# A change to a kernel

A Trainium2 kernel in raw Bass. Each change is traced through the code before it is run; then its result is given, and at the end why.

## The inputs

From the reference program:

~~~python
D_MODEL = 1024
BATCH = 1
SEQ = 1024
DEPTH = 1
DEC_BATCH = 8
DEC_SEQ = 8
PAST_LEN = 4096
PAGE_SIZE = 128
N_HEADS = 8
HEAD_DIM = 64
N_KV_HEADS = 2
GROUP = N_HEADS // N_KV_HEADS
ATTN_DIM = N_HEADS * HEAD_DIM
KV_DIM = N_KV_HEADS * HEAD_DIM
N_IDX_HEADS = 4
IDX_DIM = 64
TOPK_MAX = 256
CONV_DIM = D_MODEL - ATTN_DIM
CONV_WIDTH = 3
MIX_DIM = ATTN_DIM + CONV_DIM
D_FF = 2816
PLE_DIM = 256
ROPE_THETA = 10000.0
RMS_EPS = 1e-6
Q_BLOCK = 128
_SPLITS = (ATTN_DIM, KV_DIM, KV_DIM, N_IDX_HEADS * IDX_DIM, IDX_DIM, N_IDX_HEADS, CONV_DIM, CONV_DIM, CONV_DIM)
PROJ_DIM = ATTN_DIM + 2 * KV_DIM + N_IDX_HEADS * IDX_DIM + IDX_DIM + N_IDX_HEADS + 3 * CONV_DIM
kernel_name = 'hybrid_dsa_shortconv_macaron_step'
_drawn_inputs = setup_inputs
def setup_inputs(seed: int = 0) -> dict:
    key = jax.random.key(seed)
    ks = jax.random.split(key, 32)
    f32 = jnp.float32
    n_pages = PAST_LEN // PAGE_SIZE
    n_pool = (DEC_BATCH * n_pages * 5) // 4
    def nrm(k, shape, scale):
        return jax.random.normal(k, shape, f32) * scale
    def gain(k, shape):
        return 1.0 + 0.05 * jax.random.normal(k, shape, f32)
    page_table = jax.random.permutation(ks[0], n_pool)[:DEC_BATCH * n_pages].reshape(DEC_BATCH, n_pages).astype(jnp.int32)
    return {
        'x_prompt': nrm(ks[1], (BATCH, SEQ, D_MODEL), 1.0),
        'x_sample': nrm(ks[2], (DEC_BATCH, DEC_SEQ, D_MODEL), 1.0),
        'cache_k': nrm(ks[3], (DEPTH, n_pool, PAGE_SIZE, N_KV_HEADS, HEAD_DIM), 1.0),
        'cache_v': nrm(ks[4], (DEPTH, n_pool, PAGE_SIZE, N_KV_HEADS, HEAD_DIM), 1.0),
        'cache_idx_k': nrm(ks[5], (DEPTH, n_pool, PAGE_SIZE, IDX_DIM), 1.0),
        'state_conv': nrm(ks[6], (DEPTH, DEC_BATCH, CONV_WIDTH - 1, CONV_DIM), 1.0),
        'page_table': page_table,
        'p_prompt': nrm(ks[7], (DEPTH, BATCH, SEQ, PLE_DIM), 1.0),
        'p_sample': nrm(ks[8], (DEPTH, DEC_BATCH, DEC_SEQ, PLE_DIM), 1.0),
        'g_ffn1': gain(ks[9], (DEPTH, D_MODEL)),
        'w1_gate': nrm(ks[10], (DEPTH, D_MODEL, D_FF), D_MODEL ** -0.5),
        'w1_up': nrm(ks[11], (DEPTH, D_MODEL, D_FF), D_MODEL ** -0.5),
        'w1_down': nrm(ks[12], (DEPTH, D_FF, D_MODEL), D_FF ** -0.5),
        'g_mix': gain(ks[13], (DEPTH, D_MODEL)),
        'w_in': nrm(ks[14], (DEPTH, D_MODEL, PROJ_DIM), D_MODEL ** -0.5),
        'conv_w': nrm(ks[15], (DEPTH, CONV_WIDTH, CONV_DIM), CONV_WIDTH ** -0.5),
        'w_out': nrm(ks[16], (DEPTH, MIX_DIM, D_MODEL), MIX_DIM ** -0.5),
        'g_ffn2': gain(ks[17], (DEPTH, D_MODEL)),
        'w2_gate': nrm(ks[18], (DEPTH, D_MODEL, D_FF), D_MODEL ** -0.5),
        'w2_up': nrm(ks[19], (DEPTH, D_MODEL, D_FF), D_MODEL ** -0.5),
        'w2_down': nrm(ks[20], (DEPTH, D_FF, D_MODEL), D_FF ** -0.5),
        'g_ple': gain(ks[21], (DEPTH, D_MODEL)),
        'w_ple_gate': nrm(ks[22], (DEPTH, D_MODEL, D_MODEL), D_MODEL ** -0.5),
        'w_ple_proj': nrm(ks[23], (DEPTH, PLE_DIM, D_MODEL), PLE_DIM ** -0.5),
        'g_final': gain(ks[24], (D_MODEL,)),
    }
def setup_inputs(seed=0):
    import zlib
    import numpy as np
    out = dict(_drawn_inputs(seed))
    spreads = {}
    factors = {'g_ffn2': 3.735, 'g_ple': 7.362}
    for name, (base, spread) in spreads.items():
        noise = np.random.default_rng([zlib.crc32(name.encode()), seed]).standard_normal(out[name].shape)
        drawn = base * np.exp(spread * noise) if base else spread * noise
        out[name] = __import__('jax').numpy.asarray(drawn.astype(out[name].dtype))
    for name, factor in factors.items():
        out[name] = (out[name] * factor).astype(out[name].dtype)
    return out
~~~

## The kernel

This version passes the check below. Parts that the changes do not touch are left out, as marked.

~~~python
import numpy as np
import concourse.bass as bass
from concourse import mybir
from contextlib import ExitStack
f32, f32r, bf16, i32 = mybir.dt.float32, mybir.dt.float32r, mybir.dt.bfloat16, mybir.dt.int32
fp16 = mybir.dt.float16
ALU, ACT, AX = mybir.AluOpType, mybir.ActivationFunctionType, mybir.AxisListType
D, FF = 1024, 2816
SEQ, NB, DT = 1024, 8, 8
NS = NB * DT
T = SEQ + NS
KT, FT = D // 128, FF // 128
# ... lines 13 to 16 left out
TOPK = 256
HALF = PAST // 2
HW = HALF + DT
NEG = -3.0e38
OFF = -float(2 ** 100)
WIDTH = (576, 512)
BASE = (0, 576)
CHUNKS = ((0, 1), (2,))
CH = ((0, 288), (288, 288), (0, 512))
GROUP = (0, 0, 1)
BLOCKS = ((0, 1, 2, 3), (4, 5, 6, 7))
# ... lines 28 to 31 left out
T_IK, T_K, T_Q, T_V, T_CONV = 2, 3, 4, 8, 9
RING, PROD = 4, 3
K_RING, V_RING = 4, 8
DVE_LO = {4: 1, 7: 4}
POOL_LO = [kt for kt in range(KT) if kt not in DVE_LO.values()]
SEARCH = {"A": (2, 3), "B1": (4, 5), "B2": (6, 7)}
EARLY = 20
# ... lines 39 to 55 left out
def weave(main, groups, first=0, last=None):
# ... lines 57 to 66 left out
class Plan:
# ... lines 68 to 116 left out
    def out_proj(self, g):
        out = []
        for m in range(N_OUT):
            w = self.weight("ring", N_IN + m)
            for c in CHUNKS[g]:
                out += self.product("out", w, c, m) + [("sq", 2, c, m)]
        return out
    def embeds(self, g, rows):
        out = []
        for m in rows:
            w = self.weight("ring", N_IN + N_OUT + m)
            for c in CHUNKS[g]:
# ... lines 129 to 135 stand in the diff
        groups = []
        for s in range(len(units) + 2):
            now, one, two = [units[i] if 0 <= i < len(units) else None for i in (s, s - 1, s - 2)]
# ... lines 139 to 146 stand in the diff
    def samples(self):
        logits, slot, at = [], {}, {}
        for ch in range(16):
            for i in range(5 if ch % 4 == 3 else 4):
                slot["kq", ch, i] = len(logits)
                logits.append((ch, i))
        piece = lambda k: ("kq", *divmod(k, 4))
        put = lambda s, e: at.setdefault(s, []).append(e)
        for ch in range(16):
            n = 5 if ch % 4 == 3 else 4
            end = slot["kq", ch, n - 1]
            for i in range(n):
# ... lines 159 to 171 stand in the diff
            if k >= V_RING:
                s = max(s, slot[("vp", *divmod(k - V_RING, 4))])
            put(s, (5, ("kl", k)))
        groups = [[("kl", k)] for k in range(K_RING)] + [[("ks", 0, 0)]]
        for s in range(max(at) + 1):
            groups.append([e for rank, e in sorted(at.get(s, []), key=lambda a: a[0])])
        return groups
    def order(self):
        squares = lambda k, c: [[("sq", k, c, m)] for m in range(KT)]
        flat = lambda groups: [e for g in groups for e in g]
        ev = [("begin",)] + flat(squares(0, 0)) + [("weights",)] + self.norm(0, 0) + flat(squares(0, 1)) + self.norm(0, 1)
        first = self.two_chunks(0, range(FT))
        first = weave(first, [[("ga", i)] for i in range(NB * PAGES // 2)], 1, 140)
        ev += weave(first, squares(0, 2) + [[("sums", 0, 2)]], 20, 120)
        ev += self.down(0, PAIRS - 1, 0, 1)
        last = self.down(0, PAIRS - 1, 1, 1)
# ... lines 188 to 195 stand in the diff
        side += [[("bt", "A", j)] for j in range(27, 32)]
        side += [[("spread", 0, 2)] + [("scale", 0, 2, m) for m in range(4)], [("room", "A"), ("bties", 2)],
                 [("scale", 0, 2, m) for m in range(4, KT)], [("bties", 3)], [("vtr", 0)]]
        side += [[("st", j)] for j in range(8)]
        ev += weave(first, side, 13, None)
# ... lines 201 to 212 left out
        side = [[("iw", 1)]] + [[("isc", b, h, i) for i in range(len(idx_pieces(b)))] for b in BLOCKS[1] for h in range(4)]
# ... lines 214 to 217 left out
        side = [[("bt", "B1", j)] for j in range(EARLY, 32)] + [[("room", "B1")]] + [[("bties", b)] for b in SEARCH["B1"]]
# ... lines 219 to 226 left out
        side = squares(3, 0) + self.norm(3, 0, True) + squares(3, 1) + self.norm(3, 1, True) + [[("pe", 0)], [("pe", 1)]]
# ... lines 228 to 233 left out
        end = len(first) - 4
# ... lines 235 to 266 left out
    def n(self, kind, *key):
        return self.count[kind][key]
    def total(self, kind):
        return len(self.count.get(kind, ()))
    def number(self):
        self.ordered = {}
        def add(kind, *key):
            table = self.count.setdefault(kind, {})
            assert key not in table, (kind, key)
            table[key] = len(table) + 1
        for e in self.events:
            kind = e[0]
            if self.ends(e):
                name, w, c, key = self.products[e[1]]
                if name == "gate":
                    add("unit", *key, c)
                elif name == "in":
                    t, = key
# ... lines 285 to 292 stand in the diff
                        add(("in_act", "in_dve", "in_dve")[conv_part(t)[1]], e[1])
                        if conv_part(t)[1] == 2:
                            add("conv", conv_part(t)[0], c)
                elif name in ("out", "pg", "pj"):
                    add(name, *key, c)
            elif kind == "d":
# ... lines 299 to 318 left out
def program(nc, t_in, t_out, x_spill, idx_flat):
# ... lines 320 to 324 left out
    with ctx:
# ... lines 326 to 329 left out
        XA, XNA, XB, XNB, H, P, FREE = 63488, 81920, 118784, 135168, 167936, 180736, 197120
        ones = at("ones", [128, 128], f32, 0)
        ident = at("ident", [128, 2, 128], f32, 512)
# ... lines 333 to 338 left out
        iw = at("iw", [128, 9, 4], f32, 4416)
        bits = at("bits", [128, 32], i32, 4576)
        wgt = at("wgt", [128, 2, 128], f32, 4704)
        dg = at("dg", [128, 2, 128], f32, 4704)
        rstd = at("rstd", [128, 3, 2, 4], f32, 5728)
        small, small_i = at("small", [128, 64], f32, 5824), at("small_i", [128, 9], i32, 6080)
        carry = small[:, 0:8].rearrange("p (a b) -> p a b", b=2)
        mxr, nb, rs, ri = [small[:, 8 + 2 * j:10 + 2 * j] for j in range(4)]
        mx2, cnt, reached, room = small[:, 24:28].rearrange("p (a b) -> p a b", b=2), small[:, 28:36], small[:, 36:38], small[:, 38:40]
        s_reached, s_other, eps = small[:, 40:41], small[:, 41:42], small[:, 42:43]
        smx = small[:, 43:53].rearrange("p (a b) -> p a b", b=5)
# ... lines 350 to 356 stand in the diff
        lo = {("w", s): at(f"w_lo{s}", [128, KT, 128], f32r, 22528 + 4096 * s) for s in range(RING)}
        hi.update({("d", s): at(f"d_hi{s}", [128, KT, 128], f32r, 47104 + 4096 * s) for s in range(2)})
        lo.update({("d", s): at(f"d_lo{s}", [128, KT, 128], f32r, 55296 + 4096 * s) for s in range(2)})
        tb = [at(f"tb{i}", [128, WIDTH[0]], f32, 47104 + 2304 * i) for i in range(4)]
        rope = [at(f"rope{g}", [128, 2, WIDTH[g]], f32, 56320) for g in range(2)]
        x = [at("xa", [128, KT, WIDTH[0]], f32, XA), at("xb", [128, KT, WIDTH[1]], f32, XB)]
# ... lines 363 to 370 left out
        sq = [at(f"sq{s}", [128, 512], f32, FREE + 2048 * s) for s in range(3)]
        ssq = [at("ssq_a", [128, WIDTH[0]], f32, FREE + 6144), at("ssq_b", [128, WIDTH[1]], f32, FREE + 8448)]
# ... lines 373 to 432 left out
        ps = ctx.enter_context(nc.psum_tensor("ps", [128, 8, 512], f32))
# ... lines 434 to 437 left out
        own = lambda c: slice(CH[c][0], CH[c][0] + CH[c][1])
# ... lines 439 to 446 left out
        sq_done, ssq_done, sums_done, rms_done, recip_done = sem("sq_done"), sem("ssq_done"), sem("sums_done"), sem("rms_done"), sem("recip_done")
# ... lines 448 to 451 left out
        in_act, in_dve, rope_mul, rope_done = sem("in_act"), sem("in_dve"), sem("rope_mul"), sem("rope_done")
# ... lines 453 to 460 left out
        qk_done, smax_done, max_step, nb_done, exp_done, ri_done, dg_done = sem("qk_done"), sem("smax_done"), sem("max_step"), sem("nb_done"), sem("exp_done"), sem("ri_done"), sem("dg_done")
        tr_done, pt_done, pv_done, inv_done, o_done = sem("tr_done"), sem("pt_done"), sem("pv_done"), sem("inv_done"), sem("o_done")
# ... lines 463 to 470 left out
        def wait(eng, s, v):
            if v > 0:
                eng.wait_ge(s, v)
        def x_final(eng, k, c, m):
            if k == 0:
                eng.wait_ge(x_loaded[c][m // 4], 16)
            elif k in (1, 3):
                eng.wait_ge(acc_done, n("down", k // 2, PAIRS - 1, c, m))
            elif k == 2:
# ... lines 480 to 485 stand in the diff
            return slice(64 * (u % 2), 64 * (u % 2) + 64), u // 2
        unit_no = lambda b, r: 8 * b + r
        block = ctx.enter_context(nc.Block())
        @block.sync
        def _(sp):
# ... lines 491 to 504 left out
            def begin():
                dma(x[0][:, 0:4, own(0)], t_in["x_in"][:, 0:4, 0:CH[0][1]]).then_inc(x_loaded[0][0], 16)
                dma(consts[:, :], t_in["consts"]).then_inc(consts_loaded, 16)
                dma(ident[:, :, :], t_in["ident_tri"]).then_inc(consts_loaded, 16)
                load(0)
                load(1)
                dma(x[0][:, 0:4, own(1)], t_in["x_in"][:, 0:4, CH[1][0]:WIDTH[0]]).then_inc(x_loaded[1][0], 16)
# ... lines 512 to 560 left out
            def kv_load(k):
# ... lines 562 to 570 left out
                for b in range(2):
                    for r in range(2):
                        kt, vt, page = k_tile(k) + 2 * b + r, v_tile(k) + 2 * b + r, numbers[4 * (k % 4) + 2 * b + r]
# ... lines 574 to 580 left out
            def embed(g):
# ... lines 582 to 599 left out
        def _(pool):
# ... lines 601 to 609 left out
            def scale(k, c, m):
# ... lines 611 to 648 left out
            def keys(ch, i):
# ... lines 650 to 653 left out
            def mix(g):
                pool.wait_ge(mix_hi, 2 * g + 1)
                g_.tensor_tensor(xn_lo[g][:, 4:8, :], convf[g][:, :, :], xn_hi[g][:, 4:8, :].bitcast(f32), ALU.subtract).then_inc(mixc_ready, 1)
            def embed(g):
# ... lines 658 to 667 left out
        def _(act):
            A = nc.scalar.activation
            def begin():
                act.dma_start(x[0][:, 4:8, own(0)], t_in["x_in"][:, 4:8, 0:CH[0][1]]).then_inc(x_loaded[0][1], 16)
                act.dma_start(x[0][:, 4:8, own(1)], t_in["x_in"][:, 4:8, CH[1][0]:WIDTH[0]]).then_inc(x_loaded[1][1], 16)
                for dst, src in ((ptab[:, :], "page_table"), (conv_st[:, :, :, :], "conv_state"), (wgt[:, :, :], "wgt_sel"),
                                 (bits[:, :], "bits"), (sel_raw[:, :, :], "sel")):
                    act.dma_start(dst, t_in[src]).then_inc(rest_loaded, 16)
                for j in range(2):
                    act.dma_start(x[1][:, 4 * j:4 * j + 4, :], t_in["x_in"][:, 4 * j:4 * j + 4, BASE[1]:T]).then_inc(x_loaded[2][j], 16)
            def split(l):
# ... lines 679 to 683 left out
                elif name[0] == "d":
                    f, g, pair = name[1:4]
                    if pair:
                        act.wait_ge(down_done, n("down", f, pair - 1, CHUNKS[g][-1], KT - 1))
                    elif (f, g) != (0, 0):
                        act.wait_ge(down_done, n("down", *((f, PAIRS - 1, 1) if g else (f - 1, PAIRS - 1, 2)), KT - 1))
                    if pair == 0 and (f, g) in ((0, 1), (1, 0)):
                        side = 0 if f == 0 else 1
                        act.wait_ge(conv_done, n("conv", 3, CHUNKS[side][-1]))
                        act.wait_ge(k_stored, 16 * (side + 1))
                        act.wait_ge(k_ready, CHUNKS[side][-1] + 1)
# ... lines 695 to 708 stand in the diff
                A(sq[(k_ - 1) % 3][:, 0:CH[c][1]], x[g][:, m, own(c)], ACT.Square).then_inc(sq_done, 1)
            def sums(k, c):
                if (k, c) == (0, 2):
                    act.wait_ge(rest_loaded, 80)
                    A(sel[:, :, :].rearrange("p (a b) m -> p a (b m)", a=2), sel_raw[:, :, :], ACT.Copy).then_inc(sel_ready, 1)
                act.wait_ge(sums_done, n("sums", k, c))
                act.wait_ge(memset_done, 1)
                q = len(starts(CH[c][1]))
                A(rstd[:, c, 0, 0:q], ps[:, 7, 0:q], ACT.Sqrt, bias=eps[:, :], scale=1.0 / D).then_inc(rms_done, 1)
            def scale(k, c, m):
                if k < 4:
                    g = GROUP[c]
                    act.wait_ge(xnf_done, n("scale", k, c, m))
                    A(xn_hi[g][:, m, own(c)], xnf[g][:, m, own(c)], ACT.Copy).then_inc(xn_hi_done, 1)
            def product(pn, half):
# ... lines 724 to 727 left out
                if kind == "gate":
# ... lines 729 to 733 left out
                    A(silu[g][:, own(c)], z, ACT.Silu).then_inc(silu_done, 1)
                elif kind == "up":
# ... lines 736 to 738 left out
                    A(h_hi[g][h_at(c, j % 2)], z, ACT.Copy).then_inc(hhi_done, 1)
# ... lines 740 to 747 left out
            def projected(pn, t, c, g, z):
                o, k = CH[c]
                if t < T_V:
                    act.wait_ge(prod_done, pn + 1)
                    zt, swp = (tb[0], tb[1]) if t % 2 == 0 else (tb[2], tb[3])
# ... lines 753 to 779 left out
            def index_logits(b, h, i):
# ... lines 781 to 784 left out
                A(rl[group(b)][:, q % 2, 0:k], ps[:, 3 + q % 2, 0:k], ACT.Relu).then_inc(idx_relu, 1)
            def sample_logits(kc):
                k = 512 if kc < 8 else DT
                for gr in range(2):
                    act.wait_ge(si_mm, 2 * kc + gr + 1)
                    if gr == 0:
                        wait(act, si_w, kc - 1)
                    A(R[kc % 2][:, gr, 0:k], ps[:, (3, 5)[kc % 2] + gr, 0:k], ACT.Relu).then_inc(si_relu, 1)
            def sample_scores(kc):
                act.wait_ge(si_w, kc + 1)
                if kc == 0:
                    act.wait_ge(xnf_done, n("scale", 1, 1, KT - 1))
                half, o, k = (kc // 4, (kc % 4) * 512, 512) if kc < 8 else (1, HALF, DT)
                A(S0[64 * half:64 * half + 64, o:o + k], ps[64 * half:64 * half + 64, 7, 0:k], ACT.Copy).then_inc(si_evac, 1)
            def values(g):
                act.wait_ge(v_t, g + 1)
                A(V[:, 4 * g:4 * g + 4, :].rearrange("p a b -> p (a b)"), ps[:, 5, :], ACT.Copy).then_inc(v_copied, 1)
                if g == 0:
                    A(vn[:, :], ps[0:NS, 6, 0:128], ACT.Copy).then_inc(v_copied, 1)
            def queries(b):
                g = group(b)
                act.wait_ge(prod_done, last_in[g] + 1)
                act.wait_ge(rope_done, n("rope", T_V - 1, CHUNKS[g][-1]))
                if b - 2 in BLOCKS[g]:
                    act.wait_ge(qk_done, n("qk", b - 2, 7, len(qk_pieces(b - 2)) - 1))
                A(qb_hi[g][b % 2][:, :, :], attn[g][:, :, lcol(b):lcol(b) + 128], ACT.Copy).then_inc(q_hi_done, 1)
            def logits(b, r, i):
# ... lines 812 to 814 left out
                u, k = n("pv", b, r), 128 * (b + 1)
                act.wait_ge(nb_done, u)
                A(Sx[g][s][:, 0:k], Sx[g][s][:, 0:k], ACT.Exp, bias=nb[:, s:s + 1], scale=0.125, accum_out=rs[:, s:s + 1]).then_inc(exp_done, 1)
# ... lines 818 to 823 stand in the diff
            def keys(ch, i):
                k = n("ks", ch, i)
                s = (k - 1) % K_RING
# ... lines 827 to 829 left out
                else:
                    act.wait_ge(s_mm, n("kq", *divmod(k - 3, 4)))
                A(K_hi[(k - 1) % 2][:, :, :], kv_k[s], ACT.Copy).then_inc(K_hi_done, 1)
            def weights(ch):
# ... lines 834 to 836 left out
                A(Sa[ch % 2][:, 0:m], Sa[ch % 2][:, 0:m], ACT.Exp, bias=s_nb[:, p % 2, cc:cc + 1], scale=0.125, accum_out=s_l[:, p % 2, cc:cc + 1]).then_inc(s_exp, 1)
            def sample_transposed(ch, i):
                k = n("vt", ch, i)
                act.wait_ge(s_tr, k)
                wait(act, s_pv, k - 2)
                s = (k - 1) % 2
                if i < 4:
                    A(PTs[s][:, :, :].rearrange("p a b -> p (a b)"), ps[:, 6, 256 * s:256 * s + 256], ACT.Copy).then_inc(s_pt, 1)
                else:
                    A(PTs[s][0:NS, 0, :], ps[0:NS, 6, 256 * s:256 * s + 128], ACT.Copy).then_inc(s_pt, 1)
            def shares(p):
                act.wait_ge(s_lowest, p + 1)
                A(s_w[:, :], s_nb[:, p % 2, :], ACT.Exp, bias=s_low[:, :], scale=-1.0).then_inc(s_weight, 1)
            def mix(g):
# ... lines 851 to 854 left out
                A(xn_hi[g][:, 4:8, :], convf[g][:, :, :], ACT.Copy).then_inc(mix_hi, 1)
                A(xn_hi[g][:, 0:4, :], attn[g][:, :, :], ACT.Copy).then_inc(mix_hi, 1)
            def embed(g):
                act.wait_ge(pe_loaded[g], 32)
                for kt in range(2):
# ... lines 860 to 866 stand in the diff
        @block.vector
        def _(dve):
            v = nc.vector
# ... lines 870 to 876 left out
            def square(k, c, m):
                if m == 0:
                    return
                g, q = GROUP[c], n("ssq", k, c, m)
# ... lines 881 to 887 stand in the diff
                v.reciprocal(rstd[:, c, 1, 0:q], rstd[:, c, 0, 0:q]).then_inc(recip_done, 1)
            def spread(k, c):
                q = len(starts(CH[c][1]))
                dve.wait_ge(recip_done, n("sums", k, c))
                wait(dve, spread_done, n("spread", k, c) - 1)
                for j in range(q):
                    last = v.tensor_scalar(diag_of(k, c)[:, j, :], ident[:, 0, :], rstd[:, c, 1, j:j + 1], None, ALU.mult)
                last.then_inc(diag_done, 1)
            def scale(k, c, m):
                g = GROUP[c]
                dve.wait_ge(spread_done, n("spread", k, c))
                v.scalar_tensor_tensor(out=xnf[g][:, m, own(c)], in0=x[g][:, m, own(c)], scalar=gain(k, m),
                                       in1=ps[:, 6, 0:CH[c][1]], op0=ALU.mult, op1=ALU.mult).then_inc(xnf_done, 1)
                if k < 4 and m in DVE_LO:
                    kt = DVE_LO[m]
                    dve.wait_ge(xn_hi_done, n("xn_hi", k, c, kt))
                    v.tensor_tensor(xn_lo[g][:, kt, own(c)], xnf[g][:, kt, own(c)], xn_hi[g][:, kt, own(c)].bitcast(f32), ALU.subtract).then_inc(xn_dve, 1)
            def product(pn, half):
# ... lines 906 to 909 left out
                if kind == "up":
# ... lines 911 to 914 left out
                    v.tensor_tensor(z, silu[g][:, own(c)], z, ALU.mult).then_inc(hmul_done, 1)
                    dve.wait_ge(hhi_done, u)
                    v.tensor_tensor(h_lo[g][h_at(c, j % 2)], z, h_hi[g][h_at(c, j % 2)].bitcast(f32), ALU.subtract).then_inc(h_ready, 1)
                elif kind == "out":
# ... lines 919 to 921 left out
                    v.tensor_tensor(x[g][:, m, own(c)], z, x[g][:, m, own(c)], ALU.add).then_inc(wo_added, 1)
                elif kind == "pj":
# ... lines 924 to 926 left out
                    v.tensor_tensor(z, silu[g][:, own(c)], z, ALU.mult).then_inc(pmul_done, 1)
                    dve.wait_ge(pmul_done, n("pj", m, c))
                    v.tensor_tensor(x[g][:, m, own(c)], z, x[g][:, m, own(c)], ALU.add).then_inc(ple_done, 1)
# ... lines 930 to 934 left out
            def rotate(pn, t, c, g, z):
                zt, zs = (tb[0], tb[1]) if t % 2 == 0 else (tb[2], tb[3])
                cos, sin = rope[g][:, 0, own(c)], rope[g][:, 1, own(c)]
                o, k = CH[c]
# ... lines 939 to 941 left out
                    dve.wait_ge(k_ready, CHUNKS[g][-1] + 1)
                    dve.wait_ge(k_stored, 16 * (g + 1))
                if t == T_Q:
# ... lines 945 to 951 stand in the diff
                if t == T_IK:
                    first, at_ = FIRST[c], PPOS[c]
                    if c == 0:
                        v.tensor_tensor(ik_s[:, :], zt[:, 0:NS], zs[:, 0:NS], ALU.add)
# ... lines 956 to 962 stand in the diff
                    return
                if part == 2:
                    dve.wait_ge(prod_done, pn + 1)
                    dve.wait_ge(conv_summed, 4 * g + j + 1)
                    v.tensor_tensor(convf[g][:, j, own(c)], z, y[:, own(c)], ALU.mult).then_inc(in_dve, 1)
                    dve.drain().then_inc(conv_done, 1)
# ... lines 969 to 971 left out
                v.tensor_tensor(u[:, own(c)], z, C[:, own(c)], ALU.mult).then_inc(in_dve, 1)
                if c == 0:
                    return
                dve.wait_ge(in_dve, n("in_dve", pn))
# ... lines 976 to 997 left out
            def add(f, pair, c, q):
                g = GROUP[c]
                for m in (2 * q, 2 * q + 1):
                    i = n("down", f, pair, c, m)
                    dve.wait_ge(down_done, i)
                    v.scalar_tensor_tensor(out=x[g][:, m, own(c)], in0=ps[:, 3 + (i - 1) % 2, 0:CH[c][1]], scalar=0.5,
                                           in1=x[g][:, m, own(c)], op0=ALU.mult, op1=ALU.add).then_inc(acc_done, 1)
# ... lines 1005 to 1033 left out
            def index_scores(b, h, i):
# ... lines 1035 to 1038 left out
                wait(dve, idx_acc, q)
# ... lines 1040 to 1042 left out
                if h == 0:
                    v.tensor_scalar(s, r, iw[:, b, 0:1], None, ALU.mult).then_inc(idx_acc, 1)
                else:
                    v.scalar_tensor_tensor(out=s, in0=r, scalar=iw[:, b, h:h + 1], in1=s, op0=ALU.mult, op1=ALU.add).then_inc(idx_acc, 1)
# ... lines 1047 to 1053 left out
            def count(hit, blocks, level, op):
                for i, b in enumerate(blocks):
                    v.tensor_scalar(hit[b][:, :], sc(b), level[:, i:i + 1], None, op, ALU.add, accum_out=reached[:, i:i + 1])
            def threshold_bit(name, j):
                blocks = SEARCH[name]
                if j == 0:
                    v.memset(cand[:, :].bitcast(f32), 0.0)
                    dve.drain()
# ... lines 1062 to 1075 stand in the diff
                dve.drain()
                v.tensor_scalar(room[:, :], reached[:, :], -1.0, float(TOPK), ALU.mult, ALU.add)
                dve.drain()
            def choose(b):
                name, g = ("A" if b < 4 else "B1" if b < 6 else "B2"), group(b)
                i, k, s = SEARCH[name].index(b), 128 * (b + 1), sc(b)
                t = cand[:, :].bitcast(f32)[:, i:i + 1]
                e, ti = equal[g][:, 0:k], ties[g][:, 0:k]
                v.tensor_scalar(e, s, t, None, ALU.is_equal)
                dve.drain()
                v.tensor_tensor_scan(ti, e, e, 0.0, ALU.add, ALU.max)
                dve.drain()
                v.scalar_tensor_tensor(out=ti, in0=ti, scalar=room[:, i:i + 1], in1=e, op0=ALU.is_gt, op1=ALU.mult)
                dve.drain()
                v.scalar_tensor_tensor(out=s, in0=s, scalar=t, in1=ti, op0=ALU.is_lt, op1=ALU.add)
                dve.drain()
                v.tensor_scalar(s, s, OFF, None, ALU.mult)
                dve.drain()
            def sample_bit(j):
                if j == 0:
# ... lines 1096 to 1099 left out
                    dve.drain()
                v.tensor_scalar(s_hits[:, :], S0[:, :], s_cand[:, :].bitcast(f32), None, ALU.is_ge, ALU.add, accum_out=s_reached[:, :])
                if j < 31:
                    v.tensor_scalar(s_with_bit[:, :], s_cand[:, :], 1 << (30 - j), None, ALU.bitwise_xor)
                dve.drain()
# ... lines 1105 to 1114 stand in the diff
            def sample_choice(part):
                if part == 0:
                    dve.wait_ge(prod_done, last_in[0] + 1)
                    v.tensor_scalar(above[:, :], S0[:, :], tau, None, ALU.is_gt, ALU.add, accum_out=cnt[:, 0:1])
                    v.tensor_scalar(s_hits[:, :], S0[:, :], tau, None, ALU.is_equal, ALU.add, accum_out=cnt[:, 1:2])
                    dve.drain()
                elif part == 1:
# ... lines 1122 to 1126 left out
                    dve.drain()
                    v.tensor_scalar(cnt[:, 4:5], cnt[:, 0:1], cnt[:, 2:3], cnt[:, 3:4], ALU.add, ALU.add)
                    dve.drain()
                    v.tensor_scalar(cnt[:, 5:6], cnt[:, 4:5], -1.0, float(TOPK), ALU.mult, ALU.add)
                    dve.drain()
                else:
                    v.scalar_tensor_tensor(out=cum[:, :], in0=cum[:, :], scalar=cnt[:, 5:6], in1=s_hits[:, :], op0=ALU.is_le, op1=ALU.mult)
                    dve.drain()
                    v.tensor_tensor(above[:, :], above[:, :], cum[:, :], ALU.add)
                    dve.drain()
# ... lines 1137 to 1139 left out
                    dve.drain()
                    v.tensor_scalar(mask_new[64:128, :], new_f[64:128, :, :].rearrange("p a b -> p (a b)"), -1.0, -OFF, ALU.add, ALU.mult)
                    dve.drain().then_inc(smask_ready, 1)
            def logits(b, r, i):
# ... lines 1144 to 1151 left out
                v.tensor_tensor_reduce(out=Sx[g][s][:, o:o + k], in0=ps[:, 5, 0:k], in1=sc(b)[:, o:o + k],
                                       scale=1.0, scalar=NEG, op0=ALU.add, op1=ALU.max, accum_out=mx2[:, s, i:i + 1]).then_inc(smax_done, 1)
# ... lines 1154 to 1160 left out
                v.tensor_scalar(nb[:, s:s + 1], top, -0.125, None, ALU.mult).then_inc(nb_done, 1)
            def inverse(b, r, i):
                if i:
# ... lines 1164 to 1173 stand in the diff
                g, q, at_ = group(b), n("o", b, r), lcol(b)
                o = 256 * ((r // 2) % 2)
                dve.wait_ge(pv_done, n("pv", b, r))
                wait(dve, o_done, q - 1)
                v.tensor_copy(inv[g][:, :], ps[:, 7, o + 128:o + 256]).then_inc(inv_done, 1)
                dve.wait_ge(inv_done, q)
                v.tensor_tensor(attn[g][:, r // 2, at_:at_ + 128], ps[:, 7, o:o + 128], inv[g][:, :], ALU.mult).then_inc(o_done, 1)
            def sample_logits(ch, i):
# ... lines 1182 to 1185 left out
                if ch >= 2:
                    dve.wait_ge(s_tr, n("vt", ch - 2, min(i, 3)))
                v.tensor_scalar(Sa[ch % 2][:, 256 * i:256 * i + k], ps[:, 5, h:h + k], 1.0, None, ALU.mult, ALU.max, accum_out=smx[:, ch % 2, i:i + 1]).then_inc(s_evac, 1)
            def sample_max(ch):
                p, cc = divmod(ch, 4)
                i = 4 if cc == 3 else 3
                dve.wait_ge(s_evac, n("kq", ch, i))
                step(v.tensor_reduce(s_sum[:, :], smx[:, ch % 2, 0:i + 1], axis=AX.X, op=ALU.max), s_step)
                v.tensor_scalar(s_nb[:, p % 2, cc:cc + 1], s_sum[:, :], -0.125, None, ALU.mult).then_inc(s_nbias, 1)
# ... lines 1195 to 1203 stand in the diff
                step(v.reciprocal(s_inv[:, :], s_sum[:, :]), s_step)
                step(v.tensor_scalar(s_f[:, :], s_w[:, :], s_inv[:, :], None, ALU.mult), s_step)
# ... lines 1206 to 1211 stand in the diff
                dve.wait_ge(s_wide, p + 1)
                step(v.tensor_reduce(res[:, :], wide[:, :, :].rearrange("p a b -> p b a"), axis=AX.X, op=ALU.add), s_step)
                for b2 in range(2):
                    for h in range(2):
                        rows, cols, tok = slice(64 * h, 64 * h + 64), 64 * b2 + 32 * h, 16 * p + 8 * b2
                        last = v.tensor_copy(attn[0][rows, :, tok:tok + 8], res[rows, cols:cols + 32].rearrange("p (g t) -> p g t", t=DT))
                last.then_inc(s_o, 1)
            def mix(g):
                dve.wait_ge(mix_hi, 2 * g + 2)
                v.tensor_tensor(xn_lo[g][:, 0:4, :], attn[g][:, :, :], xn_hi[g][:, 0:4, :].bitcast(f32), ALU.subtract).then_inc(mixa_ready, 1)
# ... lines 1222 to 1228 stand in the diff
        @block.tensor
        def _(pe):
            mm = nc.tensor.matmul
# ... lines 1232 to 1245 left out
            def bank_free(pn):
                if pn < PROD:
                    return
                kind, w, c, key = products[pn - PROD]
                if kind == "gate":
                    pe.wait_ge(silu_done, n("unit", *key, c))
# ... lines 1252 to 1257 stand in the diff
                elif kind == "out":
                    pe.wait_ge(wo_added, n("out", *key, c))
                elif kind == "pg":
# ... lines 1261 to 1310 left out
            def sums(k, c):
# ... lines 1312 to 1321 left out
            def spread(k, c):
# ... lines 1323 to 1357 left out
            def sample_logits(kc):
# ... lines 1359 to 1464 left out
            def sample_values(ch, i):
                k = n("vp", ch, i)
                s = (k - 1) % 2
                end = 4 if ch % 4 == 3 else 3
# ... lines 1469 to 1497 left out
def kernel(**inputs):
# ... lines 1499 to 1507 left out
    q0, k0, v0, iq0, ik0, iw0, cb0, cc0, ch0, end = np.cumsum([0, 512, 128, 128, 256, 64, 4, 512, 512, 512])
# ... lines 1509 to 1526 left out
    ident = np.stack([np.eye(128), np.where(p[None, :] > p[:, None], NEG, 0)], 1).astype(np.float32)
# ... lines 1528 to 1536 left out
    rope = np.stack([np.cos(ang), np.sin(ang) * np.where(p % 64 < 32, -1, 1)[:, None].astype(np.float32)], 1).astype(np.float32)
# ... lines 1538 to 1568 left out
~~~

## The check

Each version is built for the chip and then run in the instruction-level simulator with its race detector on. The run must end, and the outputs must be finite and agree with the reference within bounds. A version can fail by a data race, a semaphore race, a deadlock, NaN or inf, wrong values, a read of memory that it has not written, or a refusal by the build. The simulator fills memory that was never written with NaN and refuses most reads of bytes that still belong to an earlier tile.

## Change 1, to the kernel above

~~~diff
--- before.py
+++ after.py
@@ -129,7 +129,7 @@
                 out += self.product("pg", w, c, m) + self.product("pj", None, c, m) + [("sq", 4, c, m)]
         return out
     def norm(self, k, c, apart=False):
-        groups = [[("sums", k, c)], [("spread", k, c)] + [("scale", k, c, m) for m in range(4)], [("scale", k, c, m) for m in range(4, KT)]]
+        groups = [[("sums", k, c)], [], [("spread", k, c)] + [("scale", k, c, m) for m in range(4)], [("scale", k, c, m) for m in range(4, KT)]]
         return groups if apart else [e for g in groups for e in g]
     def prompt(self, blocks):
         units = [(b, r) for b in blocks for r in range(8)]
@@ -139,8 +139,10 @@
             qk = [("qk", *now, i) for i in range(len(qk_pieces(now[0])))] if now else []
             tr = [("ptr", *one, i) for i in range(len(page_groups(one[0])))] if one else []
             pv = [("pv", *two)] if two else []
-            if now and now[1] == 0:
-                groups.append([("qb", now[0])])
+            if s == 0:
+                groups += [[("qb", now[0])], [], []]
+            elif now and now[1] == 4 and now[0] + 1 in blocks:
+                groups.append([("qb", now[0] + 1)])
             for i in range(max(len(qk), len(tr), 1)):
                 groups.append(qk[i:i + 1] + (pv if i == 0 else []) + tr[i:i + 1])
         return groups
@@ -159,13 +161,15 @@
                 s = slot["kq", ch, i]
                 put(s, (0, ("kq", ch, i)))
                 if i < 4 and (ch, i) != (15, 3):
-                    put(s, (4, ("ks", *divmod(4 * ch + i + 1, 4))))
+                    put(s, (-1, ("ks", *divmod(4 * ch + i + 1, 4))))
                 put(end + 1 + i, (3, ("vt", ch, i)))
                 put(end + 2 + i, (1, ("vp", ch, i)))
                 slot["vp", ch, i] = end + 2 + i
             put(end, (1, ("smax", ch)))
             put(end + 1 + n, (2, ("ov", ch)))
             if ch % 4 == 3:
+                put(end + 2, (5, ("vw", ch // 4)))
+                put(end + 3, (5, ("vf", ch // 4)))
                 put(end + 1 + n, (2.5, ("vo", ch // 4)))
         for k in range(K_RING, 64):
             s = slot[piece(k - K_RING)]
@@ -188,8 +192,8 @@
         ev += last[:6] + [("sums", 1, 0)] + last[6:] + [("spread", 1, 0)] + [("scale", 1, 0, m) for m in range(KT)]
         ev += [("spill", 0), ("rtab", 0), ("il", 0), ("il", 1)]
         first = weave(self.in_proj(0), self.norm(1, 1, True), 0, 2)
-        side = [[("iw", 0)], [("prep",), ("wm",)]] + [[("isc", 2, h, 0), ("isc", 2, h + 1, 0)] for h in (0, 2)]
-        side += [[("isc", 3, h, 0), ("isc", 3, h + 1, 0)] for h in (0, 2)] + [[("sil", 0)]]
+        side = [[("iw", 0)], [("prep",)]] + [[("isc", 2, h, 0), ("isc", 2, h + 1, 0)] for h in (0, 2)]
+        side += [[("isc", 3, h, 0), ("isc", 3, h + 1, 0)] for h in (0, 2)] + [[("wm",)], [("sil", 0)]]
         for kc in range(9):
             g = ([("sil", kc + 1)] if kc < 8 else []) + [("siw", kc)] + ([("il", kc + 2)] if kc + 2 < 8 else [])
             side.append(g + [("bt", "A", j) for j in range(3 * kc, 3 * kc + 3)])
@@ -285,8 +289,6 @@
                     if t < T_V:
                         add("in_act", e[1])
                         add("rope", t, c)
-                        if t != T_IK:
-                            add("in_dve", e[1])
                     elif t == T_V:
                         add("in_act", e[1])
                     else:
@@ -350,7 +352,7 @@
         s_low, s_sum, s_inv = small[:, 53:54], small[:, 54:55], small[:, 55:56]
         s_nb, s_l = [small[:, o:o + 8].rearrange("p (a b) -> p a b", b=4) for o in (16, 56)]
         s_w, s_f = small[:, 28:32], small[:, 32:36]
-        cand, with_bit, drop = [small_i[:, 2 * j:2 * j + 2] for j in range(3)]
+        cand, drop = [small_i[:, 2 * j:2 * j + 2] for j in range(2)]
         s_cand, s_with_bit, s_drop = [small_i[:, 6 + j:7 + j] for j in range(3)]
         raw = [at(f"raw{s}", [128, KT, 128], f32, 38912 + 4096 * s) for s in range(2)]
         hi = {("w", s): at(f"w_hi{s}", [128, KT, 128], f32r, 6144 + 4096 * s) for s in range(RING)}
@@ -480,6 +482,8 @@
                 eng.wait_ge(wo_added, n("out", m, c))
             else:
                 eng.wait_ge(ple_done, n("pj", m, c))
+        def in_psum(k, c):
+            return (k, c) not in ((1, 2), (2, 1), (4, 0), (4, 1))
         def diag_of(k, c):
             return diag_h if (k, c) == (0, 2) else diag_free
         def q_rows(u):
@@ -695,14 +699,17 @@
                 else:
                     act.wait_ge(down_done, n("down", 1, PAIRS - 1, 2, KT - 1))
                 A(hi[slot][:, :, :], raw[l % 2][:, :, :], ACT.Copy).then_inc(hi_done, 1)
+            added_up = [0]
             def square(k, c, m):
-                i = n("sq", k, c, m)
                 g = GROUP[c]
                 x_final(act, k, c, m)
                 if m == 0:
                     if k:
                         wait(act, sums_done, n("sums", k - 1, c))
-                    A(ssq[g][:, own(c)], x[g][:, m, own(c)], ACT.Square).then_inc(sq_done, 1)
+                    if in_psum(k, c):
+                        wait(act, ssq_done, added_up[0])
+                        added_up[0] = n("ssq", k, c, KT - 1)
+                    A(ps[:, 5, 0:CH[c][1]] if in_psum(k, c) else ssq[g][:, own(c)], x[g][:, m, own(c)], ACT.Square).then_inc(sq_done, 1)
                     return
                 k_ = n("ssq", k, c, m)
                 wait(act, ssq_done, k_ - 3)
@@ -818,6 +825,11 @@
             def transposed(b, r, i):
                 g = group(b)
                 o, k = page_groups(b)[i]
+                if i == 0:
+                    u = n("pv", b, r)
+                    act.wait_ge(ri_done, u)
+                    wait(act, pv_done, u - 2)
+                    A(dg[:, r % 2, :], ident[:, 0, :], ACT.Copy, scale=ri[:, r % 2:r % 2 + 1]).then_inc(dg_done, 1)
                 act.wait_ge(tr_done, n("ptr", b, r, i))
                 wait(act, pv_done, n("pv", b, r) - 2)
                 A(PT[g][r % 2][:, o:o + k, :].rearrange("p a b -> p (a b)"), ps[:, 6, 0:128 * k], ACT.Copy).then_inc(pt_done, 1)
@@ -860,7 +872,7 @@
                     A(pe_hi[g][kt][:, :], pe_raw[g][kt][:, :], ACT.Copy).then_inc(pe_hi_done, 1)
             does = {"begin": begin, "sp": split, "sq": square, "sums": sums, "scale": scale, "p": product, "isc": index_logits,
                     "sil": sample_logits, "siw": sample_scores, "vtr": values, "qb": queries, "qk": logits, "ptr": transposed,
-                    "ks": keys, "smax": weights, "vt": sample_transposed, "vo": shares, "mix": mix, "pe": embed}
+                    "ks": keys, "smax": weights, "vt": sample_transposed, "vw": shares, "mix": mix, "pe": embed}
             for e in events:
                 if e[0] in does:
                     does[e[0]](*e[1:])
@@ -881,7 +893,8 @@
                 dve.wait_ge(sq_done, n("sq", k, c, m))
                 if m > 1:
                     dve.wait_ge(ssq_done, n("ssq", k, c, m - 1))
-                v.tensor_tensor(ssq[g][:, own(c)], ssq[g][:, own(c)], sq[(q - 1) % 3][:, 0:CH[c][1]], ALU.add).then_inc(ssq_done, 1)
+                so_far = ps[:, 5, 0:CH[c][1]] if in_psum(k, c) else ssq[g][:, own(c)]
+                v.tensor_tensor(so_far if m < KT - 1 else ssq[g][:, own(c)], so_far, sq[(q - 1) % 3][:, 0:CH[c][1]], ALU.add).then_inc(ssq_done, 1)
             def sums(k, c):
                 q = len(starts(CH[c][1]))
                 dve.wait_ge(rms_done, n("sums", k, c))
@@ -945,7 +958,7 @@
                     dve.wait_ge(x_spilled[g], 16)
                 dve.wait_ge(in_act, n("in_act", pn))
                 if t != T_IK:
-                    v.tensor_tensor(zt[:, own(c)], z, cos, ALU.mult).then_inc(in_dve, 1)
+                    v.tensor_tensor(z, z, cos, ALU.mult)
                 else:
                     v.tensor_tensor(zt[:, own(c)], zt[:, own(c)], cos, ALU.mult)
                 step(v.tensor_tensor(zs[:, own(c)], zs[:, own(c)], sin, ALU.mult), rope_mul)
@@ -956,7 +969,7 @@
                     v.tensor_tensor(ikT[:, at_:at_ + k - first], zt[:, o + first:o + k], zs[:, o + first:o + k], ALU.add).then_inc(rope_done, 1)
                 else:
                     dst = iqT[g][:, t, own(c)] if t < T_IK else zt[:, own(c)] if t == T_K else attn[g][:, t - T_Q, own(c)]
-                    v.tensor_tensor(dst, zt[:, own(c)], zs[:, own(c)], ALU.add).then_inc(rope_done, 1)
+                    v.tensor_tensor(dst, z, zs[:, own(c)], ALU.add).then_inc(rope_done, 1)
             def convolve(pn, j, part, c, g, z):
                 C, u, y = tb[0], tb[1], tb[2]
                 if part == 0:
@@ -1062,14 +1075,12 @@
                 if name == "B1" and j == EARLY or name == "B2" and j == 0:
                     dve.wait_ge(prod_done, last_in[1] + 1)
                 count(hits if name != "B1" else early_hits if j < EARLY else late_hits, blocks, cand[:, :].bitcast(f32), ALU.is_ge)
-                if j < 31:
-                    v.tensor_scalar(with_bit[:, :], cand[:, :], 1 << (30 - j), None, ALU.bitwise_xor)
-                dve.drain()
-                v.tensor_scalar(drop[:, :], reached[:, :], TOPK - 0.5, 1.0 if j else -1.0, ALU.is_lt, ALU.mult)
                 dve.drain()
                 for i in range(2):
-                    v.tensor_scalar(cand[:, i:i + 1], drop[:, i:i + 1], 31 - j if j else 0, (with_bit if j < 31 else cand)[:, i:i + 1],
-                                    ALU.logical_shift_left, ALU.bitwise_xor)
+                    v.tensor_scalar(drop[:, i:i + 1], reached[:, i:i + 1], TOPK - 0.5, float(2 ** (31 - j)) if j else -1.0, ALU.is_lt, ALU.mult)
+                dve.drain()
+                for i in range(2):
+                    v.tensor_scalar(cand[:, i:i + 1], drop[:, i:i + 1], 1 << (30 - j) if j < 31 else 0, cand[:, i:i + 1], ALU.bitwise_xor, ALU.bitwise_xor)
                 dve.drain()
             def places_left(name):
                 count(late_hits if name == "B1" else hits, SEARCH[name], cand[:, :].bitcast(f32), ALU.is_gt)
@@ -1105,10 +1116,11 @@
                 v.tensor_copy(s_other[0:64, :], s_reached[64:128, :])
                 v.tensor_copy(s_other[64:128, :], s_reached[0:64, :])
                 dve.drain()
-                v.tensor_scalar(s_other[:, :], s_other[:, :], s_reached[:, :], None, ALU.add)
+                v.tensor_scalar(s_drop[:, :], s_other[:, :], s_reached[:, :], TOPK - 0.5, ALU.add, ALU.is_lt)
                 dve.drain()
-                v.tensor_scalar(s_drop[:, :], s_other[:, :], TOPK - 0.5, 1.0 if j else -1.0, ALU.is_lt, ALU.mult)
-                dve.drain()
+                if j == 0:
+                    v.tensor_scalar(s_drop[:, :], s_drop[:, :], -1.0, None, ALU.mult)
+                    dve.drain()
                 v.tensor_scalar(s_cand[:, :], s_drop[:, :], 31 - j if j else 0, (s_with_bit if j < 31 else s_cand)[:, :], ALU.logical_shift_left, ALU.bitwise_xor)
                 dve.drain()
             tau = s_cand[:, :].bitcast(f32)
@@ -1164,10 +1176,8 @@
                     return
                 s, u = r % 2, n("pv", b, r)
                 dve.wait_ge(exp_done, u)
+                wait(dve, dg_done, u - 2)
                 v.reciprocal(ri[:, s:s + 1], rs[:, s:s + 1]).then_inc(ri_done, 1)
-                dve.wait_ge(ri_done, u)
-                wait(dve, pv_done, u - 2)
-                v.tensor_scalar(dg[:, s, :], ident[:, 0, :], ri[:, s:s + 1], None, ALU.mult).then_inc(dg_done, 1)
             def attended(b, r):
                 if r % 2 == 0:
                     return
@@ -1195,9 +1205,10 @@
             def sample_part(ch):
                 dve.wait_ge(s_pv, n("vp", ch, 4 if ch % 4 == 3 else 3))
                 v.tensor_copy(Oc[:, ch % 4, :], ps[:, 7, 0:128]).then_inc(s_ov, 1)
-            def sample_out(p):
+            def sample_lowest(p):
                 dve.wait_ge(s_nbias, 4 * p + 4)
                 v.tensor_reduce(s_low[:, :], s_nb[:, p % 2, :], axis=AX.X, op=ALU.min).then_inc(s_lowest, 1)
+            def sample_shares(p):
                 dve.wait_ge(s_weight, p + 1)
                 step(v.tensor_tensor(s_f[:, :], s_w[:, :], s_l[:, p % 2, :], ALU.mult), s_step)
                 step(v.tensor_reduce(s_sum[:, :], s_f[:, :], axis=AX.X, op=ALU.add), s_step)
@@ -1206,6 +1217,7 @@
                 for k in range(4):
                     last = v.tensor_scalar(diag_s[:, k, :], ident[:, 0, :], s_f[:, k:k + 1], None, ALU.mult)
                 last.then_inc(s_diag, 1)
+            def sample_out(p):
                 dve.wait_ge(s_spread, p + 1)
                 dve.wait_ge(s_ov, 4 * p + 4)
                 v.tensor_tensor(wide[:, :, :], Oc[:, :, :], ps[:, 6, :].rearrange("p (a b) -> p a b", a=4), ALU.mult).then_inc(s_wide, 1)
@@ -1222,7 +1234,7 @@
             does = {"begin": begin, "sq": square, "sums": sums, "spread": spread, "scale": scale, "p": product, "d": add,
                     "iw": head_weights, "prep": prepare, "wm": head_matrix, "isc": index_scores, "bt": threshold_bit,
                     "room": places_left, "bties": choose, "st": sample_bit, "sties": sample_choice, "qk": logits, "ptr": inverse,
-                    "pv": attended, "kq": sample_logits, "smax": sample_max, "ov": sample_part, "vo": sample_out, "mix": mix}
+                    "pv": attended, "kq": sample_logits, "smax": sample_max, "ov": sample_part, "vw": sample_lowest, "vf": sample_shares, "vo": sample_out, "mix": mix}
             for e in events:
                 if e[0] in does:
                     does[e[0]](*e[1:])
@@ -1252,6 +1264,8 @@
                 elif kind == "up":
                     pe.wait_ge(h_ready, n("unit", *key, c))
                 elif kind == "in":
+                    if key[0] < T_V and key[0] != T_IK:
+                        pe.wait_ge(rope_done, n("rope", key[0], c))
                     for s, name in ((in_act, "in_act"), (in_dve, "in_dve")):
                         if (pn - PROD,) in plan.count[name]:
                             pe.wait_ge(s, n(name, pn - PROD))
~~~

### Trace

1. The hunks, roughly in order, without the DVE dispatch:
- `norm`: an empty group after `sums`.
- `prompt`: `qb` of the first block, then two empty groups; later blocks' `qb` moves to unit (b, 4).
- `samples`: `ks` rank 4 becomes -1; new events `vw` at end+2 and `vf` at end+3.
- `order`: `wm` moves behind four index groups.
- `number`: rotated products leave `in_dve`.
- `small_i`: `with_bit` goes and `drop` moves to columns 2:4.
- `in_psum`, `square` (ACT and DVE): partial sums of squares in PSUM bank 5.
- `transposed`/`inverse`: `dg` is built by ACT.
- ACT dispatch: `shares` on `vw`.
- `rotate`: `z` is multiplied in place in PSUM.
- `threshold_bit`: no `with_bit`; `sample_bit`: fewer operations for j > 0.
- `sample_out`: split in three.
- `bank_free`: new wait on `rope_done`.

2. `norm` and `prompt`. Flattening removes empty groups, and otherwise they go to `weave`, whose body is left out. Does an early `qb` overwrite queries in use? At (b, 4) it is block b+1, buffer `qb_hi[g][(b+1) % 2]`, last read by block b-1. `queries` waits `qk_done` for `("qk", b - 2, 7, last)` of its own argument, which is (b-1, 7), already emitted. It reads `attn` at `lcol(b+1)`, while `attended` is writing at `lcol(b)`, so the columns differ. With ascending blocks every `qb` is emitted once. The calls of `prompt` are left out.

3. `ks` before `kq`. For ch=0, i=0, slot 0 now has ks(0,1), then kq(0,0). For a general piece j=4ch+i+1, k=j+1 and ACT waits `s_mm` for piece k-3=j-2, whose `kq` sits in an earlier slot. For j=8 that is piece 6, before kq(1,3). The buffer `K_hi[(k - 1) % 2]` was last read by that same piece, so the wait is exact. The load `kl(j)` is put at the slot of kq(j-4), or at that of vp(j-8). For j=8 these are slot 4 and end(0)+2=5, while ks(8) is at the slot of kq(1,3)=7. The load comes earlier, and at the last piece, j=63, the same distance holds. No cycle arises.

4. `vw`, `vf`, `vo`. For p=0, ch=3, `smax` is at end, `vw` at end+2, `vf` at end+3, `vo` at end+6. DVE `sample_lowest` waits `s_nbias` 4p+4, met by `smax` at end. ACT `shares` waits `s_lowest` p+1. DVE `sample_shares` waits `s_weight` p+1. Is `s_l` complete by then? ACT's exp of ch 4p+3 precedes `shares` on the in-order ACT queue, so `s_weight` follows it. Is `s_sum` overwritten by `sample_max` between the parts? `s_sum` is both written and consumed inside `sample_shares`, and `sample_out` no longer reads it. `s_low` is rewritten for p+1 only after DVE has waited `s_weight` p+1. `s_w` is rewritten by ACT after `s_lowest` p+2, which DVE issues after its reads of `s_w`. `diag_s` for p+1 follows the wait on `s_spread` p+1 in `sample_out(p)`, so the PE has read it. The address of `diag_s` is left out.

5. `wm` later. `wgt` and `dg` share byte 4704, and `dg` is now written by another engine than the one that runs `prepare`, which reads `wgt`. Can ACT overwrite `wgt` early? ACT first waits `ri_done`, incremented by a DVE reciprocal in the prompt phase, which comes after `wm` on the in-order DVE queue. `wm` still precedes `sil` and `siw`.

6. `dg` on ACT. Unit u: DVE waits `exp_done` u and `dg_done` u-2, then writes `ri[s]`. ACT waits `ri_done` u and `pv_done` u-2, then writes `dg[:, r % 2, :]`. There are 8 units to a block, so u-2 has the same parity and is the last user of that half. In the group for step s, `pv` of unit u-1 precedes `ptr` of unit u. It needs `dg_done` u-1, given one step before, so there is no cycle at u=1, mid-block or at the last. The earlier `rs` value is safe because the exp of u+2 waits `nb_done` u+2, which comes after `inverse` of u on DVE. The Copy with a `[128,1]` scale is legal: the Trainium skill's page on ScalarE activation tables allows scale as a per-partition pointer. ident is ordered through DVE's `spread`, which used it long before `ri_done`.

7. Squares in bank 5. ACT writes `ps[:, 5, 0:CH[c][1]]` for m=0. DVE adds m=1..6 in place and sends m=7 to `ssq[g]`. The widths 288, 288 and 512 fit a 2 KiB bank in fp32. Each add has one PSUM input, as the Trainium skill's PSUM page requires of VectorE. Does ACT collide with DVE in bank 5? For m>0 ACT writes only `sq[...]`. The next m=0 waits `ssq_done` at the previous PSUM chain's m=7, and DVE's m=1 waits `sq_done` for m=1, past m=0.

8. Can two PSUM chains interleave? That would be a deadlock, since `added_up` would name a future add. `out_proj(0)` alternates c=0 and c=1, but (2, 1) is excluded. `embeds(0)` alternates (4, 0) and (4, 1), both excluded. `squares(0, c)` come one chunk after another. For (1, 0) and (1, 1) the order inside `down` is left out. `out_proj(1)` has only c=2.

9. Other users of bank 5 are `head_weights`, `head_matrix`, `values`, `sample_logits`, prompt `logits` and the `kq` scores. After a chain the PE passes `sums`, which must follow the m=7 add for its operand, so its later writes follow. Before (2, 0), `x_final` waits `wo_added`, a DVE increment after earlier DVE reads of bank 5. Whether attention is woven into a chain depends on lines of `order` left out. The visible FFN banks are 3 and 4 for `down` and 6 and 7 for spread and sums. `ssq[g]` itself is written only after ACT waited `sums_done` for k-1, carried on by `sq_done`.

10. `rotate`. `z` is multiplied after `in_act`, so ACT has read the raw values. The second product's `step` on `rope_mul` comes later on the same queue and covers the first. Then `z + zs` has one PSUM input. Can the PE refill the bank first? `bank_free` now waits `rope_done` for `key[0]` and c, which is numbered for all t < T_V. T_IK still copies through `zt` and keeps `in_act`. T_K's result still lands in `zt`. `in_dve` numbers drop together with the increments; any left-out lookup of a rotated product is unseen.

11. `threshold_bit`. j=0: drop is -1 or 0, and cand ^ 2^30 ^ drop equals the old result. j=1: drop is 2^30, equal to 1 << 30; scalar 2^29. j=16: drop 2^15, scalar 2^14. j=31: drop 1, scalar 0. All are powers of two, exact in fp32 and as int32. Both operations are xor, and cand is a pointer scalar of the same dtype as before. Drains separate count, drop and cand. Columns 2:4 no longer hold `with_bit`, and `s_*` sit at 6 to 8.

12. `sample_bit`. (other + reached) < 255.5 gives 1 or 0 in int32; counts up to 4112 are exact. At j=0 the extra product gives -1 or 0, with drains on both sides, then shift 0. At j=31 the shift is 0 on 1. The values equal the old ones.

13. No fault follows from the printed lines. The riskiest access is ACT's m=0 square into bank 5, closed by `wait(act, ssq_done, added_up[0])` and the exclusions in `in_psum`. The remaining risk is the left-out order of `down` and the weaving around bank 5, which could give a deadlock or a bank conflict. The forecast is a pass.

Verdict before the run: it passes the check (chance of passing: 79 in 100).

### Result

The version passed the check. It also gave the right result on a Trainium2 chip.

## Why change 1 passed

A near version deadlocked:

~~~text
DeadlockException: Deadlock detected!
simulate(): machine quiescent with 68 timeline(s) still parked — deadlock:
  core 0 I-13962: parked on SemWait { wait: SyncWait { sync_type: semaphore, id: 139, ant_name: Some("in_act"), wait_mode: sem_ge_imm, wait_value: Some(4), wait_reg: None }, receive_overhead_ns: 7 }
  core 0 I-22416: parked on SemWait { wait: SyncWait { sync_type: semaphore, id: 140, ant_name: Some("in_dve"), wait_mode: sem_ge_imm, wait_value: Some(1), wait_reg: None }, receive_overhead_ns: 29 }
[cut]
~~~

From that version to this one:

~~~diff
--- before.py
+++ after.py
@@ -290,6 +290,4 @@
                         add("in_act", e[1])
                         add("rope", t, c)
-                        if t != T_IK:
-                            add("in_dve", e[1])
                     elif t == T_V:
                         add("in_act", e[1])
@@ -702,6 +700,6 @@
                     act.wait_ge(down_done, n("down", 1, PAIRS - 1, 2, KT - 1))
                 A(hi[slot][:, :, :], raw[l % 2][:, :, :], ACT.Copy).then_inc(hi_done, 1)
+            added_up = [0]
             def square(k, c, m):
-                i = n("sq", k, c, m)
                 g = GROUP[c]
                 x_final(act, k, c, m)
@@ -710,5 +708,6 @@
                         wait(act, sums_done, n("sums", k - 1, c))
                     if in_psum(k, c):
-                        wait(act, ssq_done, n("ssq", k, c, 1) - 1)
+                        wait(act, ssq_done, added_up[0])
+                        added_up[0] = n("ssq", k, c, KT - 1)
                     A(ps[:, 5, 0:CH[c][1]] if in_psum(k, c) else ssq[g][:, own(c)], x[g][:, m, own(c)], ACT.Square).then_inc(sq_done, 1)
                     return
@@ -1266,4 +1265,6 @@
                     pe.wait_ge(h_ready, n("unit", *key, c))
                 elif kind == "in":
+                    if key[0] < T_V and key[0] != T_IK:
+                        pe.wait_ge(rope_done, n("rope", key[0], c))
                     for s, name in ((in_act, "in_act"), (in_dve, "in_dve")):
                         if (pn - PROD,) in plan.count[name]:
~~~

In `rotate` the first product became `v.tensor_tensor(z, z, cos, ALU.mult)`, with no increment of `in_dve`, and the last add now reads `z` from PSUM. Two things must follow. No one may wait for the lost increments, and the PE may not refill the bank until that add has read it.

The near version kept `if t != T_IK: add("in_dve", e[1])`. `bank_free` found rotated products in `plan.count["in_dve"]` and waited for increments that no line of `rotate` gives. The convolution products still increment `in_dve`, but they wait for `prod_done` or `in_act`, and both need products from a PE that is already held. The message shows a wait `in_dve` >= 1 still parked, likely the PE in `bank_free`, and `in_act` >= 4, likely a consumer of a product never issued. It names no engine. This rule comes from the code and the message.

The passing version drops the count and adds `pe.wait_ge(rope_done, n("rope", key[0], c))`. That increment hangs on the add that reads `z`, so it frees the bank at the right moment. Dropping the count without this wait would leave only `in_act`, which comes before both DVE accesses: likely a race, not run.

The near diff also replaces the bank 5 wait by `added_up[0]`. The printed part of the message, two of its 68 parked timelines, names no `ssq_done`, so it does not show whether the old wait failed.

The trace in hindsight. The forecast was right. Step 10 decided it: the `in_dve` numbers drop together with the increments, and `bank_free` waits for `rope_done`, numbered for all t < T_V. Step 13 named the bank 5 square as the riskiest access, while the near run broke on the `in_dve` count that step 10 had closed. Steps 8 and 9 rested on left-out lines for the order inside `down` and the weaving around bank 5, step 2 for the calls of `prompt`, and step 10 for unseen lookups of rotated products. The simulator pass settles these for this schedule in the simulator; the chip run separately showed a right result.

To carry over. When an instruction loses its semaphore increment because a PSUM bank is now consumed later, check that the planned count drops with it and that the bank's reuse waits for the new last reader.
